# A change to a kernel

A Trainium2 kernel in raw Bass. Each change is traced through the code before it is run; then its result is given, and at the end why.

## The inputs

From the reference program:

~~~python
D_MODEL = 1024
BATCH = 1
SEQ = 256
DEPTH = 2
GRID_W = 64
RMS_EPS = 1e-6
LB_FLOOR = 1e-12
MASK_VALUE = -1e30
A_DK = 128
A_DV = A_DK
A_WIDTH = D_MODEL // 2
A_HEADS = A_WIDTH // A_DK
HGRN_CHUNK = 32
B_DH = 64
B_WIDTH = D_MODEL - A_WIDTH
B_HEADS = B_WIDTH // B_DH
NA_KR = 8
NA_KC = 16
C_CONFIGS = ((128, 1), (512, 4), (2048, 16))
C_GROUPS = len(C_CONFIGS)
C_DH = 64
C_WIDTH = D_MODEL // 2
C_HPG = C_WIDTH // C_DH
ATTN_BLOCK = 128
POOL_WINDOWS = (2, 4, 8, 16)
POOL_CH = D_MODEL - C_WIDTH
POOL_GC = POOL_CH // len(POOL_WINDOWS)
D_FF = ((8 * D_MODEL // 3 + 255) // 256) * 256
FFN_CONV = 3
EVEN_IN = 5 * A_WIDTH + 3 * B_WIDTH
ODD_IN = 3 * C_GROUPS * C_WIDTH + POOL_CH
MIX_W = D_MODEL
N_EVEN = (DEPTH + 1) // 2
N_ODD = DEPTH // 2
kernel_name = 'hybrid_hgrn2_natten_dilated_pool_encoder'
F32 = jnp.float32
_drawn_inputs = setup_inputs
def setup_inputs(seed: int = 0) -> dict:
    key = jax.random.key(seed)
    ks = jax.random.split(key, 20)
    nrm = lambda k, shape, s=1.0: s * jax.random.normal(k, shape, F32)
    return {
        'x': nrm(ks[0], (BATCH, SEQ, D_MODEL)),
        'c': nrm(ks[1], (BATCH, D_MODEL)),
        'ada_w': nrm(ks[2], (DEPTH, D_MODEL, 6 * D_MODEL), 0.5 * D_MODEL ** -0.5),
        'ada_b': nrm(ks[3], (DEPTH, 6 * D_MODEL), 0.02),
        'norm_mix_g': 1.0 + nrm(ks[4], (DEPTH, D_MODEL), 0.1),
        'norm_ffn_g': 1.0 + nrm(ks[5], (DEPTH, D_MODEL), 0.1),
        'even_w_in': nrm(ks[6], (N_EVEN, D_MODEL, EVEN_IN), D_MODEL ** -0.5),
        'even_w_out': nrm(ks[7], (N_EVEN, MIX_W, D_MODEL), MIX_W ** -0.5),
        'hgrn_lb_logits': nrm(ks[8], (N_EVEN, A_WIDTH)),
        'hgrn_norm_g': 1.0 + nrm(ks[9], (N_EVEN, A_DV), 0.1),
        'na_rpb': nrm(ks[10], (N_EVEN, B_HEADS, 2 * NA_KR - 1, 2 * NA_KC - 1), 0.1),
        'odd_w_in': nrm(ks[11], (N_ODD, D_MODEL, ODD_IN), D_MODEL ** -0.5),
        'odd_w_out': nrm(ks[12], (N_ODD, MIX_W, D_MODEL), MIX_W ** -0.5),
        'pool_w': nrm(ks[13], (N_ODD, len(POOL_WINDOWS), POOL_GC, POOL_GC), POOL_GC ** -0.5),
        'pool_scale': 1.0 + nrm(ks[14], (N_ODD, POOL_CH), 0.1),
        'ffn_w_up': nrm(ks[15], (DEPTH, D_MODEL, 2 * D_FF), D_MODEL ** -0.5),
        'ffn_conv_w': nrm(ks[16], (DEPTH, FFN_CONV, D_FF), FFN_CONV ** -0.5),
        'ffn_conv_b': nrm(ks[17], (DEPTH, D_FF), 0.02),
        'ffn_w_down': nrm(ks[18], (DEPTH, D_FF, D_MODEL), D_FF ** -0.5),
        'final_norm_g': 1.0 + nrm(ks[19], (D_MODEL,), 0.1),
    }
def setup_inputs(seed=0):
    import zlib
    import numpy as np
    out = dict(_drawn_inputs(seed))
    spreads = {}
    factors = {'hgrn_norm_g': 3.635, 'na_rpb': 8.0, 'pool_scale': 3.041, 'ffn_conv_b': 8.0}
    for name, (base, spread) in spreads.items():
        noise = np.random.default_rng([zlib.crc32(name.encode()), seed]).standard_normal(out[name].shape)
        drawn = base * np.exp(spread * noise) if base else spread * noise
        out[name] = __import__('jax').numpy.asarray(drawn.astype(out[name].dtype))
    for name, factor in factors.items():
        out[name] = (out[name] * factor).astype(out[name].dtype)
    return out
~~~

## The kernel

This version passes the check below. Parts that the changes do not touch are left out, as marked.

~~~python
from contextlib import ExitStack
from functools import partial
import numpy as np
import concourse.bass as bass
from concourse import mybir
ALU = mybir.AluOpType
ACT = mybir.ActivationFunctionType
AX_X = mybir.AxisListType.X
F32 = mybir.dt.float32
F32R = mybir.dt.float32r
I32 = mybir.dt.int32
P = 128
D = 1024
T = 256
KT = D // P
TT = T // P
# ... lines 17 to 19 left out
D_FF = 2816
FT = D_FF // P
# ... lines 22 to 28 left out
UNIT = 2048
# ... lines 30 to 32 left out
N_EI, N_EO, N_UP, N_DN, N_OI, N_OO = 16, 4, FT, FT // 2, 20, 4
# ... lines 34 to 59 left out
SB = 64
# ... lines 61 to 64 left out
STRIPS = 4
ROW = T + 2 * T // RES
C_ID, C_MEAN, C_EPS = 0, 128, 256
C_PICK = C_EPS + 1
C_HMEAN = C_PICK + 63
C_NAT = C_HMEAN + P
C_LVL = C_NAT + GRID_W
C_FLIP = C_LVL + (SMALL - 1) * SB
# ... lines 73 to 82 stand in the diff
def slope(g, h):
    return 2.0 ** (-8.0 * (g * C_HEADS + h + 1) / (C_GROUPS * C_HEADS))
def shape_constants():
# ... lines 86 to 104 left out
    first = np.clip(c - NA_KC // 2, 0, GRID_W - NA_KC)
# ... lines 106 to 117 left out
def encoder(nc, x, c, ada_w, ada_b, norm_mix_g, norm_ffn_g, even_w_in, even_w_out, hgrn_lb_logits, hgrn_norm_g,
            na_rpb, odd_w_in, odd_w_out, pool_w, pool_scale, ffn_w_up, ffn_conv_w, ffn_conv_b, ffn_w_down,
            final_norm_g, consts_in, out):
    with ExitStack() as ctx:
        place = [(nc.sbuf_base + 63) // 64 * 64]
        def at(name, shape, dt, offset):
            return nc.alloc_sbuf_tensor_at(name, shape, dt, offset=offset)
        def sb(name, shape, dt=F32):
            n = 4
            for s in shape[1:]:
                n *= s
            t = at(name, shape, dt, place[0])
            place[0] += (n + 63) // 64 * 64
            return t
        def sem(name):
            return ctx.enter_context(nc.semaphore(name))
# ... lines 134 to 136 left out
        w_lo = sb("w_lo", [P, SPLIT, UNIT], F32R)
        ada_raw = sb("ada_raw", [P, 2, 1024])
        mod_acc = sb("mod_acc", [P, 4096])
        xT = sb("xT", [P, KT, T])
        work = sb("work", [P, KT, T])
        consts = sb("consts", [P, C_ALL])
        vecs = sb("vecs", [P, V_ALL])
        cact = sb("cact", [P, KT])
        mods = sb("mods", [P, 2, 48])
        gain = sb("gain", [P, 4, KT])
        rstd = sb("rstd", [P, T])
        rcol = sb("rcol", [P, 4, TT])
        lbt = sb("lbt", [P, 6, A_HEADS])
        mod_rows = sb("mod_rows", [P, P])
        table_sink = sb("table_sink", [P, 1])
        stat = sb("stat", [P, 4, 4])
# ... lines 153 to 158 stand in the diff
        h_lo = sb("h_lo", [P, KT, T], F32R)
        arena = place[0]
        assert arena + 69 * 1024 <= nc.sbuf_usable_end, (arena, nc.sbuf_usable_end)
        K = 1024
        squared = [at(f"squared{n}", [P, KT, T], F32, arena + first * K) for n, first in enumerate((60, 60, 60, 60))]
        ada_first = [at(f"ada_first{k}", [P, 2048], F32, arena + 8 * k * K)[:] for k in range(5)]
        ada_first += [ada_raw[:].rearrange("p s n -> p (s n)"), mod_acc[:, 2048:4096],
# ... lines 166 to 174 stand in the diff
        nbias = at("nbias", [P, NA_HEADS, 6, GRID_W], F32, arena + 32 * K)
        ns = at("ns", [P, 4, T], F32, arena + 44 * K)
        npt = at("npt", [P, 2, 2, T], F32, arena + 48 * K)
        diag = at("diag", [P, A_HEADS * TT, SB], F32, arena + 20 * K)
        att = at("att", [P, A_HEADS, TT, T], F32, arena + 32 * K)
        qk = at("qk", [P, 4, A_HEADS * T], F32, arena + 52 * K)
        own_k = at("own_k", [P, A_HEADS * T], F32, arena + 32 * K)[:]
        o_sq = at("o_sq", [P, A_HEADS * T], F32, arena + 44 * K)[:]
        hid_hi = at("hid_hi", [P, FT, T], F32R, arena)
        hid_lo = at("hid_lo", [P, FT, T], F32R, arena + 22 * K)
        conv = at("conv", [P, 2, T], F32, arena + 44 * K)
        gated = at("gated", [P, 2, T], F32, arena + 46 * K)
        hid = at("hid", [P, 2, T], F32, arena + 48 * K)
        zo = at("zo", [P, N_OI, 512], F32, arena)
        wrap_hi = at("wrap_hi", [P, KT, 2 * 64], F32R, arena + 40 * K)
        wrap_lo = at("wrap_lo", [P, KT, 2 * 64], F32R, arena + 44 * K)
# ... lines 191 to 210 left out
        acc = ctx.enter_context(nc.psum_tensor("acc", [P, 2, 512], F32))
        big = ctx.enter_context(nc.psum_tensor("big", [P, 4, 512], F32))
        aux = ctx.enter_context(nc.psum_tensor("aux", [P, 2, 512], F32))
        halved_bank = [acc[:, 0], acc[:, 1], big[:, 0], big[:, 1]]
        diag_banks = [aux[:, 0], None, big[:, 0], big[:, 1], big[:, 2], big[:, 3], aux[:, 1]]
        ident = consts[:, C_ID:C_ID + P]
# ... lines 217 to 226 left out
        s_ident, s_const, s_x, s_rows = sem("s_ident"), sem("s_const"), sem("s_x"), sem("s_rows")
# ... lines 228 to 232 left out
        first_landed = [sem(f"first_landed{part}") for part in (0, 1)]
# ... lines 234 to 243 left out
        rows_turned, vecs_ready, x_turned, x_ready, cact_ready = (
            sem("rows_turned"), sem("vecs_ready"), sem("x_turned"), sem("x_ready"), sem("cact_ready"))
        gain_ready, norm_sq, norm_sum, rstd_ready, norm_mul, h_hi_ready, h_lo_ready = (
            sem("gain_ready"), sem("norm_sq"), sem("norm_sum"), sem("rstd_ready"), sem("norm_mul"), sem("h_hi_ready"),
            sem("h_lo_ready"))
        rms_ready, gla_rms, rstd_spread = sem("rms_ready"), sem("gla_rms"), sem("rstd_spread")
        sq_added, half_used, sq_summed, fin_ready = sem("sq_added"), sem("half_used"), sem("sq_summed"), sem("fin_ready")
# ... lines 251 to 256 stand in the diff
            sem("conv_mid"), sem("conv_taps"), sem("silu_ready"), sem("hid_ready"), sem("hid_hi_ready"),
            sem("hid_lo_ready"))
        scores_read = sem("scores_read")
# ... lines 260 to 275 left out
        def stream(eng, first, count, unroll, step):
            trips = count // unroll
            if trips > 1:
                with eng.Fori(0, trips) as i:
                    for j in range(unroll):
                        step(i, first + j)
            elif trips == 1:
                for j in range(unroll):
                    step(0, first + j)
            for j in range(trips * unroll, count):
                step(0, first + j)
        def grow(eng, first, side, n, c):
            h, half = LEVELS[n], A_HEADS * T // 2
            to = qk[:, first:first + 2, c * half:(c + 1) * half].rearrange("p a (b two h) -> p a b two h", two=2,
# ... lines 290 to 297 left out
        def _(sp):
# ... lines 299 to 301 left out
            sp.dma_start(rows_a[0:8, :], c.rearrange("o (k p) -> (o k) p", p=P)).then_inc(s_c, 16)
# ... lines 303 to 307 left out
            def load_halves(n):
                for part in (0, 1):
# ... lines 310 to 312 left out
                    sp.dma_start(dst, src).then_inc(w_landed[n] if n else first_landed[part], 16)
# ... lines 314 to 321 left out
            def load(i, n, src, halves_of="k"):
# ... lines 323 to 328 left out
                if halves_of == "k":
                    k = src.shape[1]
                    dst = w_raw[:, slot, :].rearrange("p (k n) -> p k n", k=k)
                    for part in (slice(0, k // 2), slice(k // 2, k)):
                        sp.dma_start(dst[:, part, :], src[:, part, :]).then_inc(w_landed[slot], 16)
# ... lines 334 to 410 left out
        def _(pool):
            def tile_in(l, k, q, slot, i2, t2):
                pool.wait_ge(ada_used, i2 * 2 + 2 * t2 + slot - 1)
                src = ada_w[l].rearrange("(k p) n -> k p n", p=P)[bass.ds(k, 1), :, q:q + 1024]
# ... lines 415 to 424 left out
                        tile_in(l, kk * 2 + slot, col, slot, kk, base // 2)
            done = [0]
            def link(ins):
# ... lines 428 to 447 stand in the diff
            head(1, ADA2)
            block_of(0, 5120, ADA2 + 2 * KT)
            def add_squares(idx, base):
                for k in range(1, ADDED):
# ... lines 452 to 454 left out
                    pool.tensor_tensor(squared[idx - 1][:, 0, :], squared[idx - 1][:, 0, :], squared[idx - 1][:, k, :],
                                       ALU.add).then_inc(sq_summed, 1)
# ... lines 457 to 463 left out
            link(pool.tensor_tensor(s2[:, :, 1:272], pu[:, :, 0:271], pu[:, :, 1:272], ALU.add))
            link(pool.tensor_tensor(s4[:, :, 2:271], s2[:, 1:4, 1:270], s2[:, 1:4, 3:272], ALU.add))
            link(pool.tensor_tensor(s8[:, :, 4:269], s4[:, 1:3, 2:267], s4[:, 1:3, 6:271], ALU.add))
            link(pool.tensor_tensor(s4[:, 2, 8:264], s8[:, 1, 4:260], s8[:, 1, 12:268], ALU.add))
            for g, sums in enumerate((s2[:, 0, :], s4[:, 0, :], s8[:, 0, :], s4[:, 2, :])):
                link(pool.tensor_tensor(pmean[:, g, :], sums[:, 8:8 + T], consts[:, C_INV + g * T:C_INV + (g + 1) * T],
# ... lines 470 to 475 stand in the diff
            for j in range(24, 32):
                pool.wait_ge(ada_used, ADA3 + j - 1)
# ... lines 478 to 482 left out
        def _(act):
            def split_hi(i, n, parts=(0, 1)):
# ... lines 485 to 490 left out
                for half in parts:
                    if isinstance(i, int) and n == 0:
                        act.wait_ge(first_landed[half], 16)
                    part = slice(half * UNIT // 2, (half + 1) * UNIT // 2)
                    nc.scalar.activation(w_hi[:, half_slot(n), part], w_raw[:, n % RAW, part], ACT.Copy).then_inc(s_hi, 1)
# ... lines 496 to 502 left out
            def raise_x(idx, k, order=lambda a: (a, a)):
                act.wait_ge(x_updated, KT * (idx - 1) + k + 1)
                act.wait_ge(gain_ready, idx + 1)
                nc.scalar.activation(order(raised[:, k, 0:T])[0], order(xT[:, k, :])[1], ACT.Copy,
                                     scale=gain[:, idx, k:k + 1]).then_inc(raised_early, 1)
# ... lines 508 to 513 stand in the diff
                    whole_shifted, 1)
                act.wait_ge(whole_shifted, idx)
            def keep_strips(idx):
                act.wait_ge(strips_summed, idx)
                nc.scalar.activation(strip_sums(idx), aux[:, 0, 0:T], ACT.Copy).then_inc(strips_kept, 1)
            def rms(idx):
                act.wait_ge(norm_sum, idx)
                nc.scalar.activation(rcol[:, idx, :], aux[:, 0, 0:TT], ACT.Sqrt, scale=0.5,
                                     bias=consts[:, C_EPS:C_EPS + 1]).then_inc(rms_ready, 1)
            def norm(idx, shift):
                for k in range(KT):
                    act.wait_ge(norm_mul, (idx - 1) * KT + k + 1)
                    nc.scalar.activation(h_hi[:, k, :], work[:, k, :], ACT.Identity,
                                         bias=shift[:, k:k + 1]).then_inc(h_hi_ready, 1)
# ... lines 528 to 537 left out
            nc.scalar.activation(rcol[:, 0, :], rcol[:, 0, :], ACT.Sqrt, scale=1.0 / D,
                                 bias=consts[:, C_EPS:C_EPS + 1]).then_inc(rms_ready, 1)
            for b in range(4):
                act.wait_ge(x_turned, b + 1)
                nc.scalar.activation(xT[:, 2 * b:2 * b + 2, :].rearrange("p k t -> p (k t)"), big[:, b, :],
                                     ACT.Copy).then_inc(x_ready, 1)
            act.wait_ge(rstd_ready, 1)
# ... lines 545 to 551 stand in the diff
                    nc.scalar.activation(work[:, k, :], big[:, k // 2, (k % 2) * T:(k % 2 + 1) * T], ACT.Copy,
                                         scale=gain[:, 0, k:k + 1]).then_inc(x_scaled, 1)
            def shift_x(first, last):
                for k in range(first, last):
                    act.wait_ge(half_ready if k < 4 else mod_ready, 1)
                    act.wait_ge(x_scaled, k + 1)
                    nc.scalar.activation(h_hi[:, k, :], work[:, k, :], ACT.Identity, bias=mods[:, 0, k:k + 1]).then_inc(h_hi_ready, 1)
# ... lines 559 to 573 left out
            def attend_copies(s):
                r = s - 3
                if 0 <= r < PAIRS:
                    act.wait_ge(attended, 2 * r + 2)
                    nc.scalar.activation(work[:, 4 + r // 2, (r % 2) * P:(r % 2 + 1) * P], aux[:, r % 2, 0:P],
                                         ACT.Copy).then_inc(out_placed, 1)
                r = s - 2
                if 0 <= r < PAIRS:
# ... lines 582 to 584 left out
                    nc.scalar.activation(npt[:, r % 2].rearrange("p b k -> p (b k)"), aux[:, r % 2, :], ACT.Copy).then_inc(
                        probs_kept, 2)
            def attend_scale(r):
                if 0 <= r < PAIRS:
# ... lines 589 to 591 left out
                    for b in (0, 1):
                        nc.scalar.activation(ns[:, 2 * (r % 2) + b, :], big[:, 2 + r % 2, b * T:(b + 1) * T], ACT.Copy,
                                             scale=pstat[:, r % 4, 2, b:b + 1]).then_inc(out_taken, 1)
            def attend_exp(s):
                if s < PAIRS:
                    act.wait_ge(shifted, 2 * s + 2)
                    for b in (0, 1):
                        nc.scalar.activation(big[:, 2 + s % 2, b * T:(b + 1) * T], big[:, 2 + s % 2, b * T:(b + 1) * T], ACT.Exp,
                                             bias=pstat[:, s % 4, 0, b:b + 1], accum_out=pstat[:, s % 4, 1, b:b + 1]).then_inc(
                            exp_done, 1)
            def gate_key(d):
                nc.scalar.activation(qk[:, 3 * d, :], fT[d], ACT.Sigmoid, scale=-1.0).then_inc(gate_act, 1)
# ... lines 604 to 606 left out
            for p, u in enumerate(EVEN):
                n = EI + p
                act.wait_ge(w_used, n + 1)
                if p >= HALVED:
                    nc.scalar.activation(ze[:, u, :], acc[:, p % 2, :], ACT.Copy).then_inc(z_evicted, 1)
                elif p >= HALVED // 2:
                    for part in (0, 1):
                        q = 2 * (p - HALVED // 2) + part
                        nc.scalar.activation(ze[:, EVEN[q], :], halved_bank[q], ACT.Copy).then_inc(z_evicted, 1)
# ... lines 616 to 655 left out
            nc.scalar.activation(diag[:], diag_banks[0].rearrange("p (b q) -> p b q", q=SB), ACT.Copy).then_inc(diag_taken, 1)
            preload(ACT.Sqrt)
            act.wait_ge(out_placed, STEPS // 2)
            nc.scalar.activation(h_hi[:, 4:8, :], work[:, 4:8, :], ACT.Copy).then_inc(h_hi_ready, 1)
# ... lines 660 to 668 left out
            nc.scalar.activation(flat[:, 0:2, P:T + P], aux[:, 0, :].rearrange("p (h n) -> p h n", h=2), ACT.Copy).then_inc(att_copied, 1)
# ... lines 670 to 672 left out
            for b in (0, 1):
                act.wait_ge(gla_mean, b + 1)
                nc.scalar.activation(head_col[:, b, :], aux[:, b, 0:4], ACT.Sqrt,
                                     bias=consts[:, C_EPS:C_EPS + 1]).then_inc(gla_rms, 1)
            for b in (0, 1):
                act.wait_ge(gla_normed, b + 1)
                nc.scalar.activation(h_hi[:, 2 * b:2 * b + 2, :], work[:, 2 * b:2 * b + 2, :], ACT.Copy).then_inc(h_hi_ready, 1)
# ... lines 680 to 693 left out
            def ffn(l, first_up, first_down, idx):
                keep_rstd(idx)
                norm(idx, mods[:, l, 24:32])
                whole_shifts(idx, first_up, 1.0)
                for g in (0, 1):
                    act.wait_ge(whole_scaled, 2 * idx - 1 + g)
                    nc.scalar.activation(big[:, g, 0:T], big[:, g, 0:T], ACT.Identity,
                                         bias=whole_shift[:, g:g + 1]).then_inc(whole_ready, 1)
                act.wait_ge(whole_ready, l * 2 + 2)
                def up_step(i, n):
                    u = n - first_up
                    a = u % 2
                    nu = i * 4 + (l * FT + u)
                    whole = isinstance(i, int) and u == 0
                    if u % 4 == 0 and not whole:
# ... lines 709 to 716 stand in the diff
                    act.wait_ge(conv_taps, nu * 2 + 2)
                    nc.scalar.activation(gated[:, a, :], conv[:, a, :], ACT.Silu).then_inc(silu_ready, 1)
                    if not whole:
                        split_hi(i, n + SPLIT, (1,))
# ... lines 721 to 728 stand in the diff
                    split_hi(0, OI + 1)
            out_projection(EO, 1)
            ffn(0, UP0, DN0, 1)
# ... lines 732 to 743 left out
            def dil_copy(r):
                if 0 <= r < STEPS:
# ... lines 746 to 748 left out
                    nc.scalar.activation(cpt[:, r % 2, :], aux[:, r % 2, 0:ROW], ACT.Copy).then_inc(probs_kept, 1)
# ... lines 750 to 753 left out
            def dil_place(j):
                act.wait_ge(attended, STEPS + 2 * j + 2)
                nc.scalar.activation(by_residue(work[:, j // 2, :])[:, 2 * (j % 2):2 * (j % 2) + 2, :],
                                     big[:, 2 + j % 2, 0:P].rearrange("p (r b) -> p r b", r=2),
                                     ACT.Copy).then_inc(out_placed, 1)
# ... lines 759 to 763 left out
            def heads_hi(half):
                act.wait_ge(out_placed, STEPS // 2 + 4 * (half + 1))
                nc.scalar.activation(h_hi[:, 2 * half:2 * half + 2, :], work[:, 2 * half:2 * half + 2, :],
                                     ACT.Copy).then_inc(h_hi_ready, 1)
            def odd_step(p):
                n, u, bank = OI + p, ODD[p], acc[:, p % 2, :]
                act.wait_ge(w_used, n + 1)
                if p == 0:
                    whole_shifts(2, OI, SCALE)
                    for g in (0, 1):
                        act.wait_ge(whole_scaled, 3 + g)
                        ins = nc.scalar.activation(zo[:, u, g * T:(g + 1) * T], big[:, g, 0:T], ACT.Identity,
                                                   bias=whole_shift[:, g:g + 1])
                    ins.then_inc(z_evicted, 1)
                elif u < 14:
                    nc.scalar.activation(zo[:, u, :], bank, ACT.Copy, scale=SCALE if u < 6 else 1.0).then_inc(z_evicted, 1)
# ... lines 780 to 787 left out
                else:
                    nc.scalar.activation(zo[:, u, :].rearrange("p (g b r) -> p g r b", g=2, r=RES),
                                         bank.rearrange("p (g r b) -> p g r b", g=2, r=RES), ACT.Copy).then_inc(z_evicted, 1)
                if 0 < p < N_OI - 1:
                    split_hi(0, n + SPLIT)
            for p in range(N_OI):
                for s in BESIDE.get(p, ()):
                    dilated(s)
                if p == LAST_SCORES:
                    act.wait_ge(pool_mixed, 1)
                    for g in range(4):
                        nc.scalar.activation(work[:, 4 + g, :], big[:, g // 2, (g % 2) * T:(g % 2 + 1) * T], ACT.Copy,
                                             scale=vecs[:, V_PSC + g:V_PSC + g + 1]).then_inc(pool_taken, 1)
                    act.wait_ge(pool_taken, 4)
                    nc.scalar.activation(pool_hi[:], work[:, 4:8, :], ACT.Copy).then_inc(h_hi_ready, 1)
# ... lines 803 to 845 left out
            for half in (0, 1):
                act.wait_ge(y_turned, half + 1)
                nc.scalar.activation(y_tok[:, 0, half * 512:(half + 1) * 512], aux[:, half, :], ACT.Copy,
                                     scale=rstd[:, 0:1]).then_inc(y_copied[0][half], 1)
        @block.vector
        def _(dve):
# ... lines 852 to 856 left out
            def split_lo(i, n, parts=(0, 1), each=1):
                if isinstance(i, int) and n >= UNITS:
                    return
                for half in parts:
                    part = slice(half * UNIT // 2, (half + 1) * UNIT // 2)
# ... lines 862 to 878 left out
            def take_mods(e, l, first, count, bank):
# ... lines 880 to 883 left out
                dve.tensor_tensor(by_strip(mods[:].rearrange("p l n -> p (l n)")[:, at:at + count]),
                                  bank[:, P:2 * P].rearrange("p (j r) -> p r j", j=STRIPS)[:, 0:count // STRIPS, :],
                                  by_strip(vecs[:, cols]), ALU.add).then_inc(mod_ready, 1)
                dve.wait_ge(mod_ready, e + 1)
            def make_gain(idx, l, first, v):
                dve.scalar_tensor_tensor(out=gain[:, idx, :], in0=mods[:, l, first:first + KT], scalar=1.0,
                                         in1=vecs[:, v:v + KT], op0=ALU.add, op1=ALU.mult).then_inc(gain_ready, 1)
# ... lines 891 to 900 left out
            def scale_whole(idx, n, scale, order=lambda a: (a, a)):
                dve.wait_ge(w_used, n + 1)
                dve.wait_ge(whole_shifted, idx)
                for g in (0, 1):
                    to = order(big[:, g, 0:T])[0]
# ... lines 906 to 908 left out
            def norm(idx, shift, order=lambda a: (a, a), meanwhile=lambda: None):
# ... lines 910 to 914 left out
                for step in range(KT + LAG):
# ... lines 916 to 922 left out
                    dve.wait_ge(h_hi_ready, NORM_AT[idx] + k + 1)
# ... lines 924 to 926 left out
            def mixed_lo(value, part, hi=None, lo=None):
                dve.wait_ge(h_hi_ready, value)
                dve.tensor_tensor(h_lo[:, part, :] if lo is None else lo, work[:, part, :],
                                  (h_hi[:, part, :] if hi is None else hi).bitcast(F32), ALU.subtract).then_inc(h_lo_ready, 1)
            dve.wait_ge(cact_ready, 1)
            def first_tile(k, half, landed, used):
# ... lines 933 to 937 left out
                elif k < KT - 1:
                    dve.wait_ge(ada_used, used)
                    dve.scalar_tensor_tensor(out=sums, in0=tile, scalar=cact[:, k:k + 1], in1=sums, op0=ALU.mult,
                                             op1=ALU.add).then_inc(ada_used, 1)
                else:
                    dve.wait_ge(ada_used, used)
                    for kind, done in ((1, scale_summed), (0, ada_used)):
                        dve.scalar_tensor_tensor(out=sums[:, kind], in0=tile[:, kind], scalar=cact[:, k:k + 1], in1=sums[:, kind],
                                                 op0=ALU.mult, op1=ALU.add).then_inc(done, 1)
            def take_scale(half, done):
                part = slice(half * KT // 2, (half + 1) * KT // 2)
                rows = slice(8 + half * KT // 2, 8 + (half + 1) * KT // 2)
                dve.wait_ge(vecs_ready, 1)
                dve.wait_ge(scale_gathered, half + 1)
                dve.tensor_tensor(mods[:, 0, rows], aux[:, 1, part], vecs[:, V_ADAB + rows.start:V_ADAB + rows.stop],
# ... lines 953 to 959 stand in the diff
                dve.wait_ge(gathered, 1)
                dve.tensor_tensor(mods[:, 0, part], aux[:, 0, part], vecs[:, V_ADAB + part.start:V_ADAB + part.stop],
                                  ALU.add).then_inc(done, 1)
                dve.wait_ge(done, 1)
            def first_lo(first, last):
                for k in range(first, last):
                    dve.wait_ge(h_hi_ready, NORM_AT[0] + k + 1)
                    dve.scalar_tensor_tensor(out=h_lo[:, k, :], in0=work[:, k, :], scalar=mods[:, 0, k:k + 1],
                                             in1=h_hi[:, k, :].bitcast(F32), op0=ALU.add, op1=ALU.subtract).then_inc(h_lo_ready, 1)
# ... lines 969 to 994 left out
            def keep_bias(first, last):
                for b in range(first, last):
                    dve.wait_ge(bias_turned, b + 1)
                    mask = consts[:, C_NAT:C_NAT + GRID_W].unsqueeze(1).to_broadcast([P, 6, GRID_W])
                    dve.tensor_tensor(nbias[:, b], big[:, b % 4, 0:6 * GRID_W].rearrange("p (e c) -> p e c", c=GRID_W), mask,
                                      ALU.add).then_inc(bias_kept, 1)
# ... lines 1001 to 1027 left out
            for p in range(N_EI):
# ... lines 1029 to 1033 left out
                if p == 4:
# ... lines 1035 to 1040 left out
                    dve.tensor_scalar(lbt[:, 5, :], lbt[:, 0, :], -1.0, 1.0, ALU.mult, ALU.add).then_inc(lb_ready, 1)
# ... lines 1042 to 1093 left out
                                diag[0:SB].rearrange("p (h t) q -> p h t q", t=TT)[:, :, t, :])
            keep_mods(1, acc[:, 1])
            dve.wait_ge(gla_done, GLA_DONE)
# ... lines 1097 to 1103 stand in the diff
            def head_gated(b):
                dve.wait_ge(gate_act, G_ACTED)
                dve.wait_ge(gla_sq, b + 1)
                dve.scalar_tensor_tensor(out=head_work(b), in0=big[:, b, :], scalar=vecs[:, V_HG:V_HG + 1],
# ... lines 1108 to 1123 left out
            def out_projection(l, first):
                sq = squared[2 * l]
                place_shift(mods[:, l, 24:32])
                for n in range(first, first + N_EO):
                    last = n == first + N_EO - 1
                    if n >= first + 2:
# ... lines 1130 to 1133 left out
                        dve.tensor_tensor(sq[:, 0:2, :], sq[:, 0:2, :], sq[:, k:k + 2, :], ALU.add).then_inc(sq_added, 1)
                    for g in (0, 1):
# ... lines 1136 to 1140 left out
                        dve.scalar_tensor_tensor(out=xT[:, k, :], in0=acc[:, bank, g * T:(g + 1) * T],
                                                 scalar=mods[:, l, 16 + k:17 + k], in1=xT[:, k, :], op0=ALU.mult,
                                                 op1=ALU.add).then_inc(x_updated, 1)
# ... lines 1144 to 1147 left out
            def late_tile(j):
# ... lines 1149 to 1159 left out
                else:
                    ins = dve.scalar_tensor_tensor(out=sums, in0=home, scalar=cact[:, k:k + 1], in1=sums, op0=ALU.mult, op1=ALU.add)
                ins.then_inc(ada_used, 1)
            def ffn(l, first_up, first_down, idx):
                norm(idx, mods[:, l, 24:32], meanwhile=lambda: split_lo(0, first_up + 2, (1,)))
                scale_whole(idx, first_up, 1.0)
                if l == 0:
                    dve.wait_ge(acc_zeroed, 1)
                def up_step(adding):
                    def step(i, n):
# ... lines 1170 to 1176 stand in the diff
                        dve.scalar_tensor_tensor(out=conv[:, a, 1:T], in0=gate[:, 0:T - 1], scalar=tap(0),
                                                 in1=conv[:, a, 1:T], op0=ALU.mult, op1=ALU.add).then_inc(conv_taps, 1)
                        dve.wait_ge(conv_taps, nu * 2 + 1)
                        dve.scalar_tensor_tensor(out=conv[:, a, 0:T - 1], in0=gate[:, 1:T], scalar=tap(2),
                                                 in1=conv[:, a, 0:T - 1], op0=ALU.mult, op1=ALU.add).then_inc(conv_taps, 1)
                        if not whole:
                            split_lo(i, n + SPLIT, (0,), each=1)
                        dve.wait_ge(silu_ready, nu + 1)
                        dve.tensor_tensor(hid[:, a, :], gated[:, a, :], value, ALU.mult).then_inc(hid_ready, 1)
                        if not whole:
                            split_lo(i, n + SPLIT, (1,), each=1)
                        if adding:
                            add_tile(i * 2 + u // 2 - 1, u % 2, u % 2, i * 2, ADA2 // 2 + u // 2 - 1, apart=1)
                        dve.wait_ge(hid_hi_ready, nu + 1)
                        dve.tensor_tensor(hid_lo[:, bass.ds(i * 4 + u, 1), :].rearrange("p u n -> p (u n)"),
                                          hid[:, a, :],
                                          hid_hi[:, bass.ds(i * 4 + u, 1), :].rearrange("p u n -> p (u n)").bitcast(F32),
                                          ALU.subtract).then_inc(hid_lo_ready, 1)
                    return step
                if l == 0:
                    for n in (first_up, first_up + 1):
                        up_step(False)(0, n)
                    stream(dve, first_up + 2, 16, 4, up_step(True))
                    for n in range(first_up + 18, first_up + N_UP):
                        up_step(False)(0, n)
                else:
                    for u in range(N_UP):
                        up_step(False)(0, first_up + u)
# ... lines 1205 to 1209 left out
                    if l == 0 and u < KT:
                        add_tile(i * 4 + u, 2, u % 2, i * 2, (ADA2 + 2 * KT) // 2 + u // 2)
                stream(dve, first_down, N_DN - SPLIT, 4, down_step)
# ... lines 1213 to 1219 stand in the diff
                    take_mods(4, 1, 40, 8, aux[:, 1])
                for k in range(KT):
                    if k < KT - 1:
# ... lines 1223 to 1226 left out
                    dve.scalar_tensor_tensor(out=xT[:, k, :], in0=summed,
                                             scalar=mods[:, l, 40 + k:41 + k], in1=xT[:, k, :], op0=ALU.mult,
                                             op1=ALU.add).then_inc(x_updated, 1)
# ... lines 1230 to 1283 left out
            dil_shifted(15)
            dil_scaled(14)
            dil_scaled(15)
# ... lines 1287 to 1293 stand in the diff
            dve.reciprocal(rstd[:, 0:TT], rstd[:, 0:TT]).then_inc(rstd_ready, 1)
            dve.wait_ge(rstd_ready, 5)
            for half, bank in ((0, acc[:, 1, :]), (1, big[:, 0, :])):
# ... lines 1297 to 1300 left out
        def _(pe):
# ... lines 1302 to 1307 left out
            def split_ready(i, per, n):
                pe.wait_ge(s_lo, i * (2 * per) + 2 * split_index(n) + 2)
# ... lines 1310 to 1313 left out
            def feature_major(n, a, h_from=None, order=range(KT), per=1, beside=()):
                steps = [(k, g) for k in order for g in (0, 1)] if h_from is not None else \
                    [(k, g) for g in (0, 1) for k in range(KT)]
                for count, (k, g) in enumerate(steps):
                    if h_from is not None and count % (2 * per) == 0:
                        pe.wait_ge(h_lo_ready, h_from + count // (2 * per) + 1)
# ... lines 1320 to 1339 left out
            def units(first, start, count, form, freed, freed_base, fresh=2, h_from=None):
                def step(i, n):
                    split_ready(i, 2, n)
                    if not isinstance(i, int) or n - first >= fresh:
                        pe.wait_ge(freed, i * (2 * freed_per) + (freed_base + (n - first) * freed_per - freed_per))
                    form(n, (n - first) % 2, **({"h_from": h_from} if h_from is not None and n == start else {}))
                freed_per = 2 if freed is x_updated else 1
                head = min(count, max(0, first + fresh - start))
                for n in range(start, start + head):
                    step(0, n)
                stream(pe, start + head, count - head, 2, step)
# ... lines 1351 to 1413 left out
            def mod_part(count, bank, blocks, first, last):
                for g in range(first, last):
                    row, strip = g // STRIPS, P // STRIPS * (g % STRIPS)
# ... lines 1417 to 1424 left out
            def mod_turn(e, bank):
                pe.wait_ge(mod_kept, e)
                pe.transpose(bank[:, P:2 * P], mod_rows[:], ident).then_inc(mod_summed, 1)
            pe.wait_ge(s_ident, 16)
            pe.wait_ge(s_c, 16)
            pe.transpose(aux[:, 1, 0:KT], rows_a[0:8, :], ident[0:8, 0:8]).then_inc(c_turned, 1)
            def turn_x(b, by):
                for k in (2 * b, 2 * b + 1):
                    for t in range(TT):
                        to = (k % 2) * T + t * P
                        ins = by(big[:, b, to:to + P], x_tok[:, t, k * P:(k + 1) * P], t)
                return ins
# ... lines 1437 to 1448 stand in the diff
                for b in range(first, last):
                    pe.wait_ge(x_ready, b + 1)
                    turn_x(b, lambda to, block, t: pe.matmul(to, block, spread[:, t, :], start=True, stop=True,
# ... lines 1452 to 1457 left out
            def half_unit(n, part):
                q, k0 = 2 * (n % 2) + part, KT // 2 * (n // 2)
                pe.wait_ge(s_lo, 2 * n + part + 1)
                for k in range(k0, k0 + KT // 2):
                    pe.wait_ge(h_lo_ready, NORM_AT[0] + k + 1)
                    for g in (0, 1):
                        at0 = part * UNIT // 2 + (k - k0) * 256 + g * P
# ... lines 1465 to 1473 left out
            pe.wait_ge(vecs_ready, 1)
# ... lines 1475 to 1531 left out
            def within(s, c):
                h = LEVELS[s - 1]
                for hd in (2 * c, 2 * c + 1):
                    for b in range(T // SB):
                        tok = hd * T + b * SB
                        row, col = (b % 2) * SB, (hd * TT + b // 2) * SB
                        if s == 1:
                            to = acc[row:row + SB, c, P + col - c * T:P + col - c * T + SB]
                        else:
                            to = diag_banks[s][row:row + SB, col:col + SB]
# ... lines 1542 to 1550 left out
            def across(s, c):
                h = LEVELS[s - 1]
                for hd in (2 * c, 2 * c + 1):
                    for b in range(T // (2 * h)):
                        for d in (0, 1):
                            left, right = 2 * h * b, 2 * h * b + h
                            ktok, qtok = (left, right) if d == 0 else (right, left)
                            row, t = ktok % P, ktok // P
                            k0, q0 = (0 if d == 0 else 3) * S + hd * T + ktok, (2 if d == 0 else 1) * S + hd * T + qtok
                            to = aux[:, c, (hd % 2) * T + d * P:(hd % 2) * T + (d + 1) * P] if h == P else \
# ... lines 1561 to 1638 left out
            def head_mean(b):
                pe.wait_ge(gla_sq, b + 1)
                for j in range(4):
                    at0 = b * 512 + j * P
# ... lines 1643 to 1645 left out
            def head_spread(b):
                pe.wait_ge(gla_rstd, b + 1)
                for j in range(4):
                    ins = pe.matmul(big[:, 2 + b, j * P:(j + 1) * P], head_col[:, b, j:j + 1].to_broadcast([P, P]), ident,
# ... lines 1650 to 1657 left out
            part_of(EO + 1, 1, (5, 6, 7), MIX_AT[0] + 1)
            part_of(EO, 0, (0, 1), MIX_AT[0] + 2)
            part_of(EO, 0, (2, 3), MIX_AT[0] + 3, last=True)
# ... lines 1661 to 1667 stand in the diff
                    pe.wait_ge(hid_lo_ready, i * 4 + (l * FT + 2 * u + 2))
                    last = isinstance(i, int) and u == N_DN - 1
                    order = [(kk, g) for g in range(KT) for kk in (0, 1)] if last else \
                        [(kk, g) for kk in (0, 1) for g in range(KT)]
                    for kk, g in order:
                        hk = bass.ds(i * 4 + (2 * u + kk), 1)
# ... lines 1674 to 1698 left out
            def dil_scores(h, t):
# ... lines 1700 to 1705 left out
                for side in (0, 1):
                    tok0 = t * P + 64 * side
                    for block, g in enumerate((1, 2) if side == 0 else (2, 1)):
                        at0 = T + 64 * block
# ... lines 1710 to 1878 left out
~~~

## The check

Each version is built for the chip and then run in the instruction-level simulator with its race detector on. The run must end, and the outputs must be finite and agree with the reference within bounds. A version can fail by a data race, a semaphore race, a deadlock, NaN or inf, wrong values, a read of memory that it has not written, or a refusal by the build. The simulator fills memory that was never written with NaN and refuses most reads of bytes that still belong to an earlier tile.

## Change 1, to the kernel above

~~~diff
--- before.py
+++ after.py
@@ -73,10 +73,10 @@
 C_DIST = C_FLIP + P
 C_INV = C_DIST + TT * ROW
 C_ALL = C_INV + 4 * T
-V_C, V_ADAB = 0, 8
-V_NMIX, V_NFFN, V_FIN, V_PSC, V_LB, V_HG, V_CB = 104, 120, 136, 144, 148, 152, 153
-V_CW = 197
-V_ALL = V_CW + 2 * 3 * FT
+V_PSC, V_LB, V_HG, V_C, V_ADAB, V_EARLY, V_FIN = 16, 20, 24, 113, 121, 169, 233
+V_NMIX, V_NFFN, V_CB, V_CW = (0, 217), (8, 225), (25, 241), (47, 263)
+LATE_ROWS, LATE_AT, LATE_U = 80, 3, 4
+V_ALL = V_CW[1] + 3 * FT
 NORM_AT = (0, 11, 19, 30)
 ADDED = 5
 MIX_AT = (8, 27)
@@ -153,6 +153,7 @@
         head_col = stat[:, 2:4, :]
         pstat = sb("pstat", [P, 4, 3, 2])
         poolw = sb("poolw", [P, 4, P])
+        rows_late = sb("rows_late", [P, 2, P])
         place[0] += (192 - (place[0] - at_w)) % 256
         h_at = place[0]
         h_hi = sb("h_hi", [P, KT, T], F32R)
@@ -166,9 +167,9 @@
                       at("ada_first7", [P, 2048], F32, arena + 52 * K)[:]]
         spread = at("spread", [P, TT, P], F32, arena + 64 * K)
         x_tok = at("x_tok", [P, TT, D], F32, arena + 40 * K)
-        rows_a = at("rows_a", [104, P], F32, arena + 48 * K)
-        rows_b = at("rows_b", [93, P], F32, arena + 49 * K)
-        rows_c = at("rows_c", [3 * FT, 2, P], F32, arena + 50 * K)
+        rows_a = at("rows_a", [56, P], F32, arena + 48 * K)
+        rows_b = at("rows_b", [47, P], F32, arena + 49 * K)
+        rows_c = at("rows_c", [3 * FT, P], F32, arena + 50 * K)
         RPB_RUN = 5 * (2 * NA_KC - 1) + GRID_W
         nflip = at("nflip", [P, NA_HEADS, 224], F32, arena + 56 * K)
         ze = at("ze", [P, N_EI, 512], F32, arena)
@@ -251,6 +252,7 @@
         raised_early, raised_late, shift_placed = sem("raised_early"), sem("raised_late"), sem("shift_placed")
         whole_scaled, whole_shifted, whole_ready = sem("whole_scaled"), sem("whole_shifted"), sem("whole_ready")
         rstd_kept = sem("rstd_kept")
+        s_late, late_turned, late_kept = sem("s_late"), sem("late_turned"), sem("late_kept")
         strips_summed, strips_kept = sem("strips_summed"), sem("strips_kept")
         z_evicted, x_updated, dve_chain = sem("z_evicted"), sem("x_updated"), sem("dve_chain")
         conv_mid, conv_taps, silu_ready, hid_ready, hid_hi_ready, hid_lo_ready = (
@@ -428,20 +430,30 @@
                 done[0] += 1
                 ins.then_inc(pool_step, 1)
                 pool.wait_ge(pool_step, done[0])
-            pool.dma_start(rows_a[8:104, :], ada_b.rearrange("l (k p) -> (l k) p", p=P)).then_inc(s_rows, 16)
-            pool.dma_start(rows_b[0:16, :], norm_mix_g.rearrange("l (k p) -> (l k) p", p=P)).then_inc(s_rows, 16)
-            pool.dma_start(rows_b[16:32, :], norm_ffn_g.rearrange("l (k p) -> (l k) p", p=P)).then_inc(s_rows, 16)
-            pool.dma_start(rows_b[32:40, :], final_norm_g.rearrange("(k p) -> k p", p=P)).then_inc(s_rows, 16)
-            pool.dma_start(rows_b[40:44, :], pool_scale.rearrange("o (k p) -> (o k) p", p=P)).then_inc(s_rows, 16)
-            pool.dma_start(rows_b[44:48, :], hgrn_lb_logits.rearrange("o (k p) -> (o k) p", p=P)).then_inc(s_rows, 16)
-            pool.dma_start(rows_b[48:49, :], hgrn_norm_g).then_inc(s_rows, 16)
-            pool.dma_start(rows_b[49:93, :], ffn_conv_b.rearrange("l (k p) -> (l k) p", p=P)).then_inc(s_rows, 16)
-            for l in (0, 1):
-                pool.dma_start(rows_c[:, l, :], ffn_conv_w[l].rearrange("j (k p) -> (j k) p", p=P)).then_inc(s_rows, 16)
+            by_rows = lambda a: a.rearrange("(k p) -> k p", p=P)
+            pool.dma_start(rows_a[8:56, :], by_rows(ada_b[0])).then_inc(s_rows, 16)
+            pool.dma_start(rows_b[0:8, :], by_rows(norm_mix_g[0])).then_inc(s_rows, 16)
+            pool.dma_start(rows_b[8:16, :], by_rows(norm_ffn_g[0])).then_inc(s_rows, 16)
+            pool.dma_start(rows_b[16:20, :], by_rows(pool_scale[0])).then_inc(s_rows, 16)
+            pool.dma_start(rows_b[20:24, :], by_rows(hgrn_lb_logits[0])).then_inc(s_rows, 16)
+            pool.dma_start(rows_b[24:25, :], hgrn_norm_g).then_inc(s_rows, 16)
+            pool.dma_start(rows_b[25:47, :], by_rows(ffn_conv_b[0])).then_inc(s_rows, 16)
+            pool.dma_start(rows_c[:], ffn_conv_w[0].rearrange("j (k p) -> (j k) p", p=P)).then_inc(s_rows, 16)
             def first_tiles(first, last):
                 for tile in range(first, min(last, ADA1_POOL)):
                     tile_in(0, tile % KT, 2048 + tile // KT * 1024, tile % 2, 0, (ADA1 + tile) // 2)
             first_tiles(0, ADA1_POOL)
+            def late_rows(part, row, vectors):
+                pool.dma_start(rows_late[row:row + vectors.shape[0], part, :], vectors).then_inc(s_late, 16)
+            late_rows(0, 0, by_rows(ada_b[1]))
+            late_rows(0, 48, by_rows(norm_mix_g[1]))
+            late_rows(0, 56, by_rows(norm_ffn_g[1]))
+            late_rows(1, 0, by_rows(final_norm_g))
+            late_rows(0, 64, by_rows(ffn_conv_b[1])[0:LATE_U])
+            late_rows(1, 8, by_rows(ffn_conv_b[1])[LATE_U:FT])
+            for tap in range(3):
+                late_rows(0, 68 + tap * LATE_U, by_rows(ffn_conv_w[1, tap])[0:LATE_U])
+                late_rows(1, 26 + tap * (FT - LATE_U), by_rows(ffn_conv_w[1, tap])[LATE_U:FT])
             pool.wait_ge(mod_gathered, 2)
             pool.wait_ge(s_lo, 2 * (EO + 2))
             pool.memset(mod_acc[:], 0.0).then_inc(acc_zeroed, 1)
@@ -470,6 +482,7 @@
                                         ALU.mult))
             pool.tensor_tensor(pmean[:], pmean[:], u, ALU.subtract).then_inc(pool_step, 1)
             pool.wait_ge(h_lo_ready, NORM_AT[3] + KT)
+            pool.wait_ge(late_kept, 6)
             for k in range(KT):
                 ins = pool.tensor_scalar(fin[:, k, :], ident, vecs[:, V_FIN + k:V_FIN + k + 1], None, ALU.mult)
             ins.then_inc(fin_ready, 1)
@@ -508,6 +521,20 @@
             def keep_rstd(idx):
                 act.wait_ge(rstd_spread, idx)
                 nc.scalar.activation(rstd[:], aux[:, 0, T:2 * T], ACT.Copy).then_inc(rstd_kept, 1)
+            def keep_late(part):
+                act.wait_ge(late_turned, part + 1)
+                taps = vecs[:, V_CW[1]:V_CW[1] + 3 * FT].rearrange("p (j u) -> p j u", j=3)
+                if part == 0:
+                    pieces = ((vecs[:, V_EARLY:V_FIN], 0, 64), (vecs[:, V_CB[1]:V_CB[1] + LATE_U], 64, 68),
+                              (taps[:, :, 0:LATE_U], 68, 80))
+                else:
+                    pieces = ((vecs[:, V_FIN:V_FIN + KT], 0, 8), (vecs[:, V_CB[1] + LATE_U:V_CB[1] + FT], 8, 26),
+                              (taps[:, :, LATE_U:FT], 26, 80))
+                for to, first, last in pieces:
+                    turned_rows = aux[:, 1, first:last]
+                    if len(to.shape) == 3:
+                        turned_rows = turned_rows.rearrange("p (j u) -> p j u", j=3)
+                    nc.scalar.activation(to, turned_rows, ACT.Copy).then_inc(late_kept, 1)
             def whole_shifts(idx, n, scale):
                 act.wait_ge(w_used, n + 1)
                 nc.scalar.activation(whole_shift.unsqueeze(2), big[:, 0:2, T:T + 1], ACT.Copy, scale=scale).then_inc(
@@ -545,7 +572,7 @@
             for t in range(TT):
                 nc.scalar.activation(spread[:, t, :], ident, ACT.Copy, scale=rcol[:, 0, t:t + 1]).then_inc(spread_ready, 1)
             act.wait_ge(rows_turned, 1)
-            nc.scalar.activation(vecs[:, 0:V_ALL], aux[:, 0, 0:V_ALL], ACT.Copy).then_inc(vecs_ready, 1)
+            nc.scalar.activation(vecs[:, 0:V_EARLY], aux[:, 0, 0:V_EARLY], ACT.Copy).then_inc(vecs_ready, 1)
             def scale_x(first, last):
                 for k in range(first, last):
                     act.wait_ge(y_ready, k // 2 + 1)
@@ -709,8 +736,8 @@
                         preload(ACT.Silu)
                     act.wait_ge(w_used, i * 4 + n + 1)
                     nc.scalar.activation(conv[:, a, :], big[:, 0, 0:T] if whole else acc[:, a, 0:T], ACT.Identity,
-                                         bias=vecs[:, bass.ds(i * 4 + (V_CB + l * FT + u), 1)],
-                                         scale=vecs[:, bass.ds(i * 4 + (V_CW + l * 3 * FT + FT + u), 1)]
+                                         bias=vecs[:, bass.ds(i * 4 + (V_CB[l] + u), 1)],
+                                         scale=vecs[:, bass.ds(i * 4 + (V_CW[l] + FT + u), 1)]
                                          ).then_inc(conv_mid, 1)
                     if not whole:
                         split_hi(i, n + SPLIT, (0,))
@@ -721,8 +748,10 @@
                     act.wait_ge(hid_ready, nu + 1)
                     nc.scalar.activation(hid_hi[:, bass.ds(i * 4 + u, 1), :].rearrange("p u n -> p (u n)"),
                                          hid[:, a, :], ACT.Copy).then_inc(hid_hi_ready, 1)
-                up_step(0, first_up)
-                stream(act, first_up + 1, N_UP - 1, 4, up_step)
+                for u in range(LATE_AT + 1):
+                    up_step(0, first_up + u)
+                keep_late(l)
+                stream(act, first_up + LATE_AT + 1, N_UP - LATE_AT - 1, 4, up_step)
                 preload(ACT.Sqrt)
                 stream(act, first_down, N_DN - SPLIT, 4, lambda i, n: split_hi(i, n + SPLIT))
                 if l == 0:
@@ -953,7 +982,7 @@
                                   ALU.add).then_inc(scale_ready, 1)
                 dve.wait_ge(scale_ready, half + 1)
                 dve.scalar_tensor_tensor(out=gain[:, 0, part], in0=mods[:, 0, rows], scalar=1.0,
-                                         in1=vecs[:, V_NMIX + part.start:V_NMIX + part.stop], op0=ALU.add,
+                                         in1=vecs[:, V_NMIX[0] + part.start:V_NMIX[0] + part.stop], op0=ALU.add,
                                          op1=ALU.mult).then_inc(done, 1)
             def take_shift(half, gathered, done):
                 part = slice(half * KT // 2, (half + 1) * KT // 2)
@@ -1097,7 +1126,7 @@
             dve.tensor_copy(att[:, 2:4].rearrange("p h t n -> p h (t n)")[:, :, P:T + P],
                             aux[:, 1, :].rearrange("p (h n) -> p h n", h=2)).then_inc(att_ready, 1)
             take_mods(1, 0, 16, 24, acc[:, 1])
-            make_gain(1, 0, 32, V_NFFN)
+            make_gain(1, 0, 32, V_NFFN[0])
             split_lo(0, EO + 1)
             def head_work(b):
                 return work[:, 2 * b:2 * b + 2, :].rearrange("p k t -> p (k t)")
@@ -1170,7 +1199,7 @@
                         u = n - first_up
                         a = u % 2
                         nu = i * 4 + (l * FT + u)
-                        tap = lambda j: vecs[:, bass.ds(i * 4 + (V_CW + l * 3 * FT + j * FT + u), 1)]
+                        tap = lambda j: vecs[:, bass.ds(i * 4 + (V_CW[l] + j * FT + u), 1)]
                         whole = isinstance(i, int) and u == 0
                         gate, value = (big[:, 0, 0:T], big[:, 1, 0:T]) if whole else (acc[:, a, 0:T], acc[:, a, T:2 * T])
                         dve.wait_ge(conv_mid, nu + 1)
@@ -1213,7 +1242,7 @@
                 if l == 0:
                     keep_mods(2, aux[:, 1])
                     take_mods(2, 0, 40, 24, aux[:, 1])
-                    make_gain(2, 1, 8, V_NMIX + KT)
+                    make_gain(2, 1, 8, V_NMIX[1])
                     place_shift(mods[:, 1, 0:8])
                 else:
                     keep_mods(4, aux[:, 1])
@@ -1287,7 +1316,7 @@
             mixed_lo(MIX_AT[1] + 3, slice(2, 4))
             keep_mods(3, big[:, 1])
             take_mods(3, 1, 16, 24, big[:, 1])
-            make_gain(3, 1, 32, V_NFFN + KT)
+            make_gain(3, 1, 32, V_NFFN[1])
             out_projection(1, OO)
             ffn(1, UP1, DN1, 3)
             dve.wait_ge(rms_ready, 5)
@@ -1437,12 +1466,10 @@
             pe.wait_ge(s_x, 16)
             for b in range(4):
                 turn_x(b, lambda to, block, t: pe.transpose(to, block, ident)).then_inc(x_turned, 1)
-            pe.wait_ge(s_rows, 16 * 10)
-            pe.transpose(aux[:, 0, 0:104], rows_a[:], ident[0:104, 0:104])
-            pe.transpose(aux[:, 0, 104:197], rows_b[:], ident[0:93, 0:93])
-            for l in (0, 1):
-                at0 = V_CW + l * 3 * FT
-                ins = pe.transpose(aux[:, 0, at0:at0 + 3 * FT], rows_c[:, l, :], ident[0:3 * FT, 0:3 * FT])
+            pe.wait_ge(s_rows, 16 * 8)
+            pe.transpose(aux[:, 0, 0:47], rows_b[:], ident[0:47, 0:47])
+            pe.transpose(aux[:, 0, 47:113], rows_c[:], ident[0:3 * FT, 0:3 * FT])
+            ins = pe.transpose(aux[:, 0, 113:V_EARLY], rows_a[:], ident[0:56, 0:56])
             ins.then_inc(rows_turned, 1)
             pe.wait_ge(spread_ready, TT)
             def normed_x(first, last):
@@ -1661,7 +1688,13 @@
             part_of(EO + 1, 1, (0, 1, 2, 3), MIX_AT[0] + 3, last=True)
             def ffn(l, first_up, first_down, idx):
                 whole_unit(idx, first_up, partial(norm_sum_of_sums, idx, l))
-                units(first_up, first_up + 1, N_UP - 1, feature_major, hid_ready, l * FT, fresh=3, h_from=NORM_AT[idx])
+                units(first_up, first_up + 1, LATE_AT - 1, feature_major, hid_ready, l * FT, fresh=3, h_from=NORM_AT[idx])
+                split_ready(0, 2, first_up + LATE_AT)
+                pe.wait_ge(hid_ready, l * FT + LATE_AT - 1)
+                pe.wait_ge(s_late, 16 * 12)
+                pe.transpose(aux[:, 1, 0:LATE_ROWS], rows_late[0:LATE_ROWS, l, :],
+                             ident[0:LATE_ROWS, 0:LATE_ROWS]).then_inc(late_turned, 1)
+                units(first_up, first_up + LATE_AT, N_UP - LATE_AT, feature_major, hid_ready, l * FT, fresh=3)
                 def down_unit(i, n):
                     split_ready(i, 2, n)
                     u = n - first_down
~~~

### Trace

1. Diff by hunk.
- Constants: new `vecs` columns, with layer 0 early and layer 1 late; `LATE_ROWS, LATE_AT, LATE_U = 80, 3, 4`.
- SBUF: `rows_late` [P,2,P], 1 KiB per partition.
- `rows_a/b/c` shrink to 56/47/66 rows.
- Semaphores `s_late`, `late_turned`, `late_kept`.
- Pool: 8 early DMAs on `s_rows`, late DMAs on `s_late`; a `late_kept` wait before `fin`.
- ACT: `keep_late`; `vecs[:, 0:V_EARLY]`; indexed `V_CB[l]`, `V_CW[l]`; four peeled up steps, then `keep_late(l)`, then the stream.
- DVE: `V_NMIX[...]`, `V_NFFN[...]`, `tap` re-indexed.
- PE: three early transposes into `aux[:, 0]`; in `ffn`, two units, a transpose into `aux[:, 1, 0:80]`, then the rest.

2. Are the early columns right? `rows_b`: norm_mix 0-7, norm_ffn 8-15, pool_scale 16-19, lb 20-23, hgrn 24, conv_b 25-46. The transpose writes columns 0:47, matching `V_PSC, V_LB, V_HG = 16, 20, 24` and `V_CB[0] = 25`. `rows_c` gives 47:113, and `V_CW[0]` is 47. `rows_a` holds c in 8 rows and then 48 of `ada_b`, so 113:169; `V_C` is 113, `V_ADAB` 121, `V_EARLY` 169. There are eight `s_rows` DMAs against `16 * 8`. The early map is consistent.

3. Late columns. Part 0: `ada_b[1]` 0-47, norm_mix 48-55, norm_ffn 56-63, conv_b 64-67, taps 68-79. `vecs[:, V_EARLY:V_FIN]` is 169:233, 64 wide, so `ada_b[1]` starts at 169 = 121+48, norm_mix at 217, norm_ffn at 225. Part 1: final 0-7, conv_b 8-25 (18), taps 26+18j up to 80. `V_CB[1]` ends at 263 = `V_CW[1]`, and 263+66 = 329 = `V_ALL`. All 80 rows of each part are written, so the transpose reads nothing unwritten. DMAs: 6 + 2*3 = 12, and `pe.wait_ge(s_late, 16 * 12)` needs all of them, so no partial count can satisfy it.

4. Do PE counts still match? Before, `units` from first_up+1 with fresh=3 had head 2 and streamed 19 from first_up+3. Now the first call has count 2, head = min(2, 2) = 2, and streams nothing. The explicit `hid_ready` wait is `l*FT + 2`, what a step at n-first=3 asks (base+3-1). The second call has head 0 and streams 19: 9 trips of 2, then the last unit. `h_from` belongs only to unit 1. Counts agree.

5. Is aux bank 1 free at the transpose? `hid_ready >= l*FT+2` implies DVE and ACT have passed `norm` and the first steps, hence earlier reads on those queues. The next printed use is `keep_mods(2, aux[:, 1])` or `keep_mods(4, aux[:, 1])` after the down loop. The PE lines that fill that bank are left out, so an earlier partial fill cannot be excluded, though nothing printed shows one. `keep_late` reads only after `late_turned >= part + 1`.

6. ACT loop. Peeled u = 0..3, then `stream(act, first_up + 4, 18, 4)`: trips 4 covering u = 4..19, tail u = 20, 21. Each `bass.ds(i * 4 + ...)` advances by 4 with the unroll, so indices hold. u=3 waits `w_used` for unit 3, which PE issues after the transpose; `keep_late` comes later still on ACT. PE goes on to unit 4 without waiting for `late_kept`. No cycle here.

7. Readers on other engines. `take_mods(2, 0, 40, 24, ...)` reads bias columns past 169 on DVE after the down loop. DVE has by then waited `hid_hi_ready` of u >= 4, which ACT raises after `keep_late(0)` in its strict FIFO. `make_gain(2, ...)` and `make_gain(3, ...)` follow likewise. DVE's `tap(0)` for l=1, u=4 waits `conv_mid`, raised by ACT's conv after `keep_late(1)`. Pool's `fin` waits `late_kept, 6`: three per part, so both parts complete. These are ordered.

8. Does Pool's new wait block anything ACT needs? Pool now reaches tiles 24..31 only after `keep_late(1)`, that is after up step u=3 of layer 1. If DVE consumed tile 24 between u=0 and u=3 there would be a cycle: DVE on Pool, Pool on ACT, ACT on DVE's `conv_taps`. The place where `late_tile(24)` is called is in left-out lines, so this stays open and no verdict rests on it.

9. Now ACT reading its own late columns in layer 1. u = 0..3 use columns 241..244 and the four early taps, written in `ffn(0)`; ACT has since waited on many later events, such as `conv_taps`, which rest on its later work. For u = 4, the queue after step 3 is:
- `act.wait_ge(late_turned, 2)`;
- copy to `vecs[:, 233:241]`;
- copy to `vecs[:, 245:263]`;
- copy to the taps `[:, :, 4:22]`, each `.then_inc(late_kept, 1)`;
- `preload(ACT.Silu)`, since 4 % 4 == 0;
- `act.wait_ge(w_used, i * 4 + n + 1)`;
- conv with `bias=vecs[:, 241+4]` and `scale=vecs[:, 263+22+4]`.
Bias column 245 and scale column 289 are written by the second and third copies.

10. Does any wait between them cover those writes? `w_used` for unit 4 comes from PE, whose unit 4 waits only on `split_ready` and `hid_ready >= FT + 3`, that is u = 2. Neither needs the copies. `split_ready` for unit 4 rests on splits that ACT issued before `keep_late`. `late_kept` is awaited only by Pool. `preload` is defined out of sight, but a table preload has no evident reason to wait on `late_kept`.

11. Is same-engine order enough on ACT? FIFO issue is not completion. The Trainium skill's VectorE page says the pipeline flush does not make a same-engine read-after-write safe, measured with a statistic used as the next op's per-partition scalar, and names a ScalarE accumulator output used as the next `scale` operand as stale too. The kernel follows that rule on ACT: `whole_shifts` writes `whole_shift` and then runs `act.wait_ge(whole_shifted, idx)` before it serves as bias; `act.wait_ge(pool_taken, 4)` precedes its own reader; `shift_x` waits `x_scaled`. `keep_late` has no such wait. The intervening preload might hide the staleness on a chip in one measured form, but it is no semaphore edge for a race detector.

12. Remaining: `rows_late` adds 1024 bytes before an alignment to 256, so the phase of `h_hi` is kept; the total cannot be formed. ACT reads PSUM and writes SBUF fp32, which is legal. The transpose is 80x128 with an 80x80 identity, also legal.

13. Weighing: the main finding is the unordered ACT write of `vecs` late columns (part 1) and the ACT read of the same bytes as bias and scale at layer 1, u = 4. It occurs on every schedule as an absent edge. The possible Pool cycle is second, resting on unseen lines. The forecast is a data race; a pass would need a hidden wait in `preload` or a detector that accepts ACT's own order.

Verdict before the run: it fails with a data race (chance of passing: 30 in 100).

### Result

The version failed with a data race.

~~~text
RaceCondition: Single-core race (core 0)
READ(vecs_57) without proper synchronization with prior op WRITE(vecs_57) which is Activation instruction #532, but this READ is only synchronized with Activation instructions through #528.
Prior Instruction I-1975 : ACT Activation out=[dt.float32@vecs_57_set+245:[[329, 128], [1, 18]]] in=[dt.float32@aux_set+520:[[1024, 128], [1, 18]], 0, 1, 0] func=ActivationFunctionType.Copy  update:S[late_kept]++1
Current Instruction I-2000 : ACT Activation out=[dt.float32@conv_99_set:[[512, 128], [1, 256]]] in=[dt.float32@acc_set:[[1024, 128], [1, 256]], dt.float32@vecs_57_set:R[Activation_tmp_1992][[329, 128], [1, 1]], dt.float32@vecs_57_set:R[Activation_tmp_1998][[329, 128], [1, 1]], 0] func=ActivationFunctionType.Identity  update:S[conv_mid]++1
  Fi
~~~

## Trying a fix

Steps 9 to 11 found it: I-1975 (#532) is `keep_late(1)`'s copy to columns 245:263, and I-2000 is the conv of u = 4, ordered only through #528. ACT must await all its `late_kept` increments before that conv. The message breaks off at "Fi".

~~~diff
--- before.py
+++ after.py
@@ -536,4 +536,5 @@
                         turned_rows = turned_rows.rearrange("p (j u) -> p j u", j=3)
                     nc.scalar.activation(to, turned_rows, ACT.Copy).then_inc(late_kept, 1)
+                act.wait_ge(late_kept, 3 * part + 3)
             def whole_shifts(idx, n, scale):
                 act.wait_ge(w_used, n + 1)
~~~

Each `keep_late` makes three copies, so 3 and then 6 cover every copy, the taps' column 289 included. ACT waits on its own earlier work, which adds no cycle. Step 8's Pool cycle is unlikely: Pool loads tile 24 only after `norm` in `ffn(1)`, and the printed up steps of layer 1 consume no tile. A hidden clash on `aux[:, 1]` remains the main risk. Chance of passing: 87 in 100.

The patched version passed the check.

The run confirms that `act.wait_ge(late_kept, 3 * part + 3)` cures the race; the patched version was not run on a chip. It makes ACT's next work wait for the copies' completion and keeps the rest of the change. No other printed place needs mending. That Pool loads tile 24 after its printed waits rests partly on left-out lines 478 to 482.

## Why change 1 failed

The deciding rule, borne out by the race report, is that a same-engine read after write on ScalarE or VectorE needs a wait or an explicit drain; the Trainium skill's VectorE page says that the pipeline flush does not make it safe. Before the change, the layer 1 columns came from one early copy that raised `vecs_ready`, long before the conv steps and with many waits between.

Harm on a chip is unclear: the stale operand that the page measured had no instruction between, while here the taps copy and `preload`, whose body is left out, stand between the bias write and its read, and `preload` alone stands between the write of scale column 289 and its read.

The trace in hindsight. The forecast was right, and steps 9 to 11 decided it.

Step 5 rested on left-out PE fills of aux bank 1. Step 10 guessed that `preload` carries no covering wait; the reported race agrees with that.

Step 8 stays open on the printed lines: layer 1 runs `up_step(False)`, whose printed body calls no `late_tile`, but the left-out rest of `split_lo`, which it calls, and the left-out lines after the loop's `up_step(False)` call are unseen.

The patched version keeps Pool's `late_kept, 6` wait, the transposes and `rows_late`, so the doubts about a Pool cycle, the bank and the space did not fail the check there.

To carry over. When a write is moved to just before a read of the same bytes on the same ScalarE or VectorE queue, as the late bias and scale columns are here, check that this engine, before the read, waits on the write's semaphore or on an event that itself follows the write's completion, or has an explicit drain; a wait by another engine alone does not cover it.
